# A change to a kernel

A Trainium2 kernel in raw Bass. Each change is traced through the code before it is run; then its result is given, and at the end why.

## The inputs

From the reference program:

~~~python
D_MODEL = 1024
BATCH = 1
SEQ = 512
DEPTH = 2
DEC_BATCH = 8
DEC_SEQ = 4
PAST_LEN = 256
PAGE_SIZE = 128
N_EVEN = (DEPTH + 1) // 2
N_ODD = DEPTH // 2
A_WIDTH = D_MODEL // 4
A_KERNEL = 3
DIL_GROUPS = ((128, 1), (512, 4), (2048, 16))
N_GROUPS_B = len(DIL_GROUPS)
HEADS_PER_GROUP = 4
HEAD_DIM = 64
B_QKV = N_GROUPS_B * HEADS_PER_GROUP * HEAD_DIM
B_OUT = HEADS_PER_GROUP * HEAD_DIM
IN_COLS = 3 * A_WIDTH + 3 * B_QKV
MIX_OUT = A_WIDTH + B_OUT
C_WIDTH = D_MODEL
C_KERNEL = 31
N_EXPERT_GROUPS = 4
EXPERTS_PER_GROUP = 8
N_EXPERTS = N_EXPERT_GROUPS * EXPERTS_PER_GROUP
TOP_K_IN_GROUP = 2
D_EXPERT = D_MODEL // 4
RMS_EPS = 1e-6
LN_EPS = 1e-5
NEG_INF = -1e30
kernel_name = "hybrid_shortconv_dilated_conformer_hmoe_step"
~~~

The reference program's inputs, by name, type and shape:

~~~text
x_prompt: float32 [1, 512, 1024]
x_sample: float32 [8, 4, 1024]
state_shortconv: float32 [1, 8, 2, 256]
cache_kv_w128: float32 [1, 8, 128, 2, 4, 64]
cache_kv_w512: float32 [1, 8, 256, 2, 4, 64]
cache_kv_w2048: float32 [1, 8, 256, 2, 4, 64]
state_conformer: float32 [1, 8, 30, 1024]
g_mix: float32 [2, 1024]
g_ffn: float32 [2, 1024]
g_final: float32 [1024]
w_in: float32 [1, 1024, 3072]
conv_a_w: float32 [1, 3, 256]
w_out: float32 [1, 512, 1024]
w_pw1: float32 [1, 1024, 2048]
b_pw1: float32 [1, 2048]
dw_w: float32 [1, 31, 1024]
dw_b: float32 [1, 1024]
ln_g: float32 [1, 1024]
ln_b: float32 [1, 1024]
w_pw2: float32 [1, 1024, 1024]
b_pw2: float32 [1, 1024]
w_router_group: float32 [2, 1024, 4]
b_router_group: float32 [2, 4]
w_router_expert: float32 [2, 1024, 32]
b_router_expert: float32 [2, 32]
w_gate: float32 [2, 32, 1024, 256]
w_up: float32 [2, 32, 1024, 256]
w_down: float32 [2, 32, 256, 1024]
~~~

## The kernel

This version passes the check below. Parts that the changes do not touch are left out, as marked.

~~~python
from contextlib import ExitStack
import concourse.bass as bass
import numpy as np
from concourse import mybir
F32 = mybir.dt.float32
BF16 = mybir.dt.bfloat16
I32 = mybir.dt.int32
ALU = mybir.AluOpType
ACT = mybir.ActivationFunctionType
AX = mybir.AxisListType
P = 128
D = 1024
KD = D // P
SEQ = 512
DEC_B, DEC_T = 8, 4
SAMPLES = DEC_B * DEC_T
TOK = SEQ + SAMPLES
# ... lines 18 to 44 left out
UP = SEQ + CK - 1
# ... lines 46 to 77 left out
A_ST = A_PT + 2 * 512
A_NB = A_YT + 4 * TOK
# ... lines 80 to 84 left out
PAIRS = [(kind, u, c) for c in range(2) for kind in range(2) for u in range(2)]
# ... lines 86 to 112 left out
def program(nc, x_in, w_mix0, kv_in, w_out, w_pw1, w_pw2, w_moe, smalls, consts, masks, rows, st_a, st_c,
            y_out, k_out, v_out, ua_p_out, ua_s_out, uc_p_out, uc_s_out):
    ctx = ExitStack()
    with ctx:
# ... lines 117 to 120 left out
        xn_dram = nc.dram_tensor("normed_rows", (TOK, D), F32, kind="Internal").ap()
        ys_dram = nc.dram_tensor("expert_outputs", (4 * TOK, 512), F32, kind="Internal").ap()
        spare_dram = nc.dram_tensor("spare_rows", (JOB, 32), F32, kind="Internal").ap()
        ring = sb("ring", [P, SLOTS, SLOT])
        X = sb("X", [P, TILES, D])
# ... lines 126 to 140 left out
        psum = ctx.enter_context(nc.psum_tensor("psum", [P, 8, 512], F32))
# ... lines 142 to 186 left out
        s_done = sem("s_done")
        max_ready = sem("max_ready")
        exp_done = sem("exp_done")
# ... lines 190 to 281 left out
        sc = [[view(A_SC + 1024 * b + 512 * hh, 512) for hh in range(2)] for b in range(2)]
        pT = [view(A_PT + 512 * b, 512) for b in range(2)]
        stt = view(A_ST, 64, "p (s k t h) -> p s k t h", s=2, k=2, t=4)
        moved = view(A_NB, 256)
        shares = view(A_NB + 256, 96)
# ... lines 287 to 347 left out
        def tiles_of(call):
            return list(enumerate(ODD_ORDER if call % 2 else range(TILES)))
# ... lines 350 to 402 left out
        def spans(n):
            kind, u, _ = PAIRS[n]
            ends = (P, 3 * P) if kind == 0 and u == 0 else (2 * P, 4 * P)
            return [(2 * u, 0, ends[0]), (2 * u + 1, ends[0], ends[1])]
        @block.sync
        def _(sp):
            def tokens_in(i):
                sp.dma_start(X[0:ROWS[i], i, :], x_in[P * i:P * i + ROWS[i], :]).then_inc(tile_in[i], 16)
# ... lines 411 to 519 left out
            sp.dma_start(uc_p_out, cu[:, :, SEQ:UP]).then_inc(outs_done, 16)
# ... lines 521 to 528 left out
        def _(pool):
# ... lines 530 to 542 left out
            for g in range(GROUPS):
                for r in range(2):
                    for hh in range(2):
                        for bb in range(2):
                            src = qkT[64 * hh:64 * hh + 64, 2 * g + r, SEQ:TOK].rearrange(
                                "p (q b i) -> p q b i", q=4, b=2)[:, :, bb, :]
                            c = 16 * bb + 4 * (2 * r + hh)
                            dst = qbd[64 * hh:64 * hh + 64, g, r, :, :].rearrange(
# ... lines 551 to 663 left out
            for c in range(KD):
# ... lines 665 to 667 left out
                rows_ = cs[:, c, :, :]
                windows = bass.AP(rows_.tensor, rows_.offset, [rows_.ap[0], [US, DEC_B], [1, DEC_T], [1, CK]])
# ... lines 670 to 682 left out
        def _(act):
            links = [0]
            def link(ins):
                links[0] += 1
                ins.then_inc(act_link, 1)
                act.wait_ge(act_link, links[0])
            def norm(call):
                act.wait_ge(stats_set, 1)
                nc.scalar.activation(stat[:, 1, 7:8], eps[:, 0:1], ACT.Sqrt)
                for s, i in tiles_of(call):
# ... lines 693 to 703 left out
                        t.then_inc(spread_kept, 1)
                    wait_residual(act, call, s, i)
                    link(nc.scalar.activation(xn[0:r, :], X[0:r, i, :], ACT.Square,
                                              accum_out=stat[0:r, 0, i:i + 1]))
                    nc.scalar.activation(stat[0:r, 1, i:i + 1], stat[0:r, 0, i:i + 1], ACT.Sqrt, scale=1.0 / D,
                                         bias=eps[0:r, 0:1]).then_inc(root_ready, 1)
                    if call < 4:
                        act.wait_ge(inv_ready, TILES * call + s + 1)
                        nc.scalar.activation(xn[0:r, :], X[0:r, i, :], ACT.Copy,
                                             scale=stat[0:r, 2, i:i + 1]).then_inc(xn_ready, 1)
                    if call % 2:
                        act.wait_ge(xn_ready, TILES * call + s + 1)
                        act.dma_start(xn_dram[P * i:P * i + r, :], xn[0:r, :]).then_inc(moe.xn_out[s % 2], 16)
            norm(0)
            def copy_pair(q):
                scale = SCALE if q < 2 else 1.0
                act.wait_ge(half_product, product(q, "p1"))
                nc.scalar.activation(of_pair(q, 0, 1), psum[:, mix_bank(q, "p1"), 0:HALF], ACT.Copy, scale=scale
                                     ).then_inc(mix_copied, 1)
                act.wait_ge(half_product, product(q, "p5"))
                nc.scalar.activation(of_pair(q, 1, 1), psum[:, mix_bank(q, "p5"), 0:HALF], ACT.Copy, scale=scale
                                     ).then_inc(mix_copied, 1)
            for m in range(23):
                b = proj_bank(m)
                if m == 20:
                    act.wait_ge(ss_max, 1)
                    nc.scalar.activation(ps, ps, ACT.Exp, bias=vec[:, 0:1], accum_out=vec[:, 1:2]).then_inc(ss_exp, 1)
                if 19 <= m <= 20:
                    continue
                if 2 <= m < 12:
                    if m % 2 == 0:
                        copy_pair(m // 2 - 1)
                    if m == 11:
                        act.wait_ge(proj_kept, 12)
                        act.dma_start(k_out, qkT[:, 6:12, :]).then_inc(outs_done, 16)
                    continue
                act.wait_ge(proj_done, m + 1)
                if m == 16:
                    for q in range(4):
                        t = nc.scalar.activation(vS[0:SAMPLES, 4, 192 * q:192 * q + 192],
                                                 psum[32 * q:32 * q + 32, b, 0:192], ACT.Copy)
                        if q < 3:
                            link(t)
                    t.then_inc(proj_kept, 1)
                    continue
                if 12 <= m < 16:
                    link(nc.scalar.activation(vS[:, m - 12, 0:256], psum[:, b, 0:256], ACT.Copy))
                    nc.scalar.activation(vS[:, m - 12, 256:768], psum[:, b + 1, :], ACT.Copy).then_inc(proj_kept, 1)
                    continue
                dst = qkT[:, m, :] if m < 12 else (aIn[:, m - 17, :] if m < 19 else gB[:, m - 21, :])
                nc.scalar.activation(dst.rearrange("p (h t) -> p h t", h=2), psum[:, b:b + 2, 0:HALF],
                                     ACT.Copy, scale=SCALE if m < 6 else 1.0).then_inc(proj_kept, 1)
                if m == 17:
                    act.wait_ge(proj_kept, 17)
                    act.dma_start(v_out[0:SEQ, 0:256].rearrange("(i p) c -> p i c", p=P), vS[:, 0:4, 0:256]
                                  ).then_inc(outs_done, 16)
                    act.dma_start(v_out[0:SEQ, 256:768].rearrange("(p r) c -> p r c", r=4), vS[:, 0:4, 256:768]
                                  ).then_inc(outs_done, 16)
                    act.dma_start(v_out[SEQ:TOK, :], vS[0:SAMPLES, 4, :]).then_inc(outs_done, 16)
            act.wait_ge(u_made, 6)
            act.dma_start(ua_p_out, uP[:, :, SEQ:SEQ + 2]).then_inc(outs_done, 16)
            act.dma_start(ua_s_out, uS[:, :, :, 4:6]).then_inc(outs_done, 16)
# ... lines 766 to 775 stand in the diff
                if n == 0:
                    act.wait_ge(samples_turned, 1)
                    nc.scalar.activation(view(A_PTC, 384), psum[:, 6, 0:384], ACT.Copy).then_inc(ss_kept, 1)
                    nc.scalar.activation(view(A_PTC + 384, P, parts=64), psum[0:64, 6, 384:512], ACT.Copy
                                         ).then_inc(ss_kept, 1)
                    nc.scalar.activation(view(A_PTN, 384, parts=32), psum[0:32, 7, 0:384], ACT.Copy
                                         ).then_inc(ss_kept, 1)
                if n == 3:
# ... lines 784 to 795 stand in the diff
                nc.scalar.activation(g4, g4, ACT.Exp).then_inc(moe.exps, 1)
                act.wait_ge(moe.shifts, 2 * n + 2)
                nc.scalar.activation(vec[:, 30:35], vec[:, 25:30], ACT.Exp).then_inc(moe.exps, 1)
                nc.scalar.activation(vec[:, 62:63], eps[:, 0:1], ACT.Silu)
                act.sem_inc(ex[n].kept, 1)
                act.wait_ge(moe.jobs, n + 1)
                def silu(it, u, first):
                    act.wait_ge(moe.gu_done, MSLOTS * it + (EXPERTS * n + u + 1))
                    if not first or u:
                        act.wait_ge(moe.act_ready, MSLOTS * it + (EXPERTS * n + u))
                    nc.scalar.activation(sg, psum[:, u % 2, 0:P], ACT.Silu).then_inc(moe.sg_ready, 1)
                def keep_y(it, u, first):
                    b = u % 3
                    act.wait_ge(moe.down_done, MSLOTS * it + (EXPERTS * n + u + 1))
                    if not first or u >= 3:
                        act.wait_ge(moe.y_out[b], 32 * it + 16 * (n * len(range(b, EXPERTS, 3)) + u // 3))
                    nc.scalar.activation(yj[b], psum[:, 4 + u % 2, :], ACT.Copy).then_inc(moe.y_kept, 1)
                def further(it, u):
                    def count(what):
                        return act.value_load(jt[0:1, bass.ds(MSLOTS * it + (EXPERTS * what + u), 1)],
                                                min_val=0, max_val=MORE)
                    chunks = count(0)
                    with act.If(chunks > 0):
                        before = count(1)
                        with act.Fori(0, chunks) as c:
                            act.wait_ge(ex[n].gu, before + c + 1)
                            nc.scalar.activation(more_act(n, 0), psum[:, 6, 0:P], ACT.Silu).then_inc(ex[n].sg, 1)
                            act.wait_ge(ex[n].out, 16 * (before + c) + 16)
                            act.sem_inc(moe.seen, 1)
                            act.wait_ge(ex[n].down, before + c + 1)
                            nc.scalar.activation(ye, psum[:, 6, :], ACT.Copy).then_inc(ex[n].kept, 1)
                def body(it, first, jobs):
                    for u in range(jobs):
                        if later(first, u):
                            further(it, u - 1)
                        silu(it, u, first)
                        if later(first, u):
                            keep_y(it, u - 1, first)
                over_experts(act, body)
                further(EXPERTS // MSLOTS, EXPERTS % MSLOTS - 1)
                keep_y(EXPERTS // MSLOTS, EXPERTS % MSLOTS - 1, False)
                if n == 1:
                    act.dma_start(gfin, rows[1:2, :].to_broadcast([P, D])).then_inc(row_in, 16)
                further_chunks, before_last = (act.value_load(jt[0:1, o:o + 1], min_val=0, max_val=MORE)
                                               for o in (EXPERTS - 1, 2 * EXPERTS - 1))
                for b in range(3):
                    act.wait_ge(moe.y_out[b], 16 * (n + 1) * len(range(b, EXPERTS, 3)))
                act.wait_ge(ex[n].out, 16 * (before_last + further_chunks) + 16)
                act.sem_inc(moe.all_out, 1)
            act.wait_ge(outs_done, 16 * 6)
            norm(1)
            experts(0)
            norm(2)
            def keep_sconv(c):
                act.wait_ge(sconv_summed, c + 1)
                out = cT[:, c, SEQ:TOK]
                nc.scalar.activation(out, out, ACT.Identity, bias=sv[:, V_DWB + c:V_DWB + c + 1]
                                     ).then_inc(sconv_kept, 1)
            def keep_parts(n):
                act.wait_ge(part_done, n + 1)
                if n:
                    act.wait_ge(pe_conv_done, n)
                nc.scalar.activation(parts, psum[:, 4:8, :], ACT.Copy).then_inc(part_kept, 1)
            def keep_pe_conv(n):
                c = PE_CONV[n]
                act.wait_ge(pe_conv_done, n + 1)
                nc.scalar.activation(cT[:, c, 0:SEQ], psum[:, 4, :], ACT.Identity,
                                     bias=sv[:, V_DWB + c:V_DWB + c + 1]).then_inc(pe_conv_kept, 1)
            def first_tap(c):
                act.wait_ge(u_ready, c + 1)
                nc.scalar.activation(cT[:, c, 0:SEQ], cu[:, c, 0:SEQ], ACT.Identity,
# ... lines 867 to 893 left out
            for h, (lo, hi) in enumerate(LN_PART):
# ... lines 895 to 907 left out
        def _(dve):
            links = [0]
            def link(ins):
                links[0] += 1
                ins.then_inc(dve_link, 1)
                dve.wait_ge(dve_link, links[0])
# ... lines 914 to 919 left out
            def norm(call, update):
                hT = hT_of(call)
                ahead = call == 2
                order = [i for _, i in tiles_of(call)]
# ... lines 924 to 948 left out
            def norm_and_route(call, done):
                n = call // 2
                logits, pick_group, pick_first, pick_second, places = routing(n)
                def update(s, h):
                    i = ODD_ORDER[s]
                    r = ROWS[i]
                    cols = slice(512 * h, 512 * h + 512)
                    if call == 3 and h == 0:
                        link(nc.vector.tensor_tensor(X[0:r, i, :], X[0:r, i, :], brow[0:r, :], ALU.add))
# ... lines 958 to 963 left out
                    nc.vector.tensor_tensor(X[0:r, i, cols], X[0:r, i, cols], src, ALU.add).then_inc(x_half, 1)
# ... lines 965 to 1052 left out
                dve.wait_ge(half_product, product(q, "p6"))
                add_product(of_pair(q, 0, 1), "p6", q, of_pair(q, 0, 1))
                dve.wait_ge(mix_summed, summed(f"u2_{q}"))
                add_product(of_pair(q, 1, 0), "p7", q, of_pair(q, 0, 1))
                dve.wait_ge(mix_copied, 2 * q + 2)
                dve.wait_ge(mix_summed, summed(f"u3_{q}"))
                t5 = of_pair(q, 1, 1)
                mix("u4", of_pair(q, 0, 1), of_pair(q, 0, 1), t5, ALU.add)
                mix("c22", t5, t5, of_pair(q, 1, 0), ALU.add)
                dve.wait_ge(mix_summed, summed(f"c22_{q}"))
                add_product(of_pair(q, 1, 0), "p4", q, of_pair(q, 1, 0))
                if q < 4:
                    sum_of("s2", q + 1)
                dve.wait_ge(half_product, product(q, "p3"))
                add_product(of_pair(q, 0, 1), "p3", q, of_pair(q, 0, 1))
                dve.wait_ge(mix_summed, summed(f"c12_{q}"))
                dve.sem_inc(proj_kept, 2)
                if q < 4:
                    sum_of("s4", q + 1)
            for c in range(2):
                b = proj_bank(19 + c)
                dve.wait_ge(proj_done, 20 + c)
                dve.wait_ge(proj_kept, 18 + c)
                if c == 0:
                    dve.wait_ge(state_a_in, 16)
                    dve.wait_ge(pool_link, 1)
                nc.vector.tensor_tensor(uP[:, c, 2:2 + HALF], psum[:, b, 0:HALF], aIn[:, c, 0:HALF],
                                        ALU.mult).then_inc(u_made, 1)
                nc.vector.tensor_tensor(uP[:, c, 2 + HALF:2 + SEQ], psum[:, b + 1, 0:SEQ - HALF],
                                        aIn[:, c, HALF:SEQ], ALU.mult).then_inc(u_made, 1)
                nc.vector.tensor_tensor(
                    uS[:, c, :, 2:6], psum[:, b + 1, SEQ - HALF:HALF].rearrange("p (b t) -> p b t", b=DEC_B),
                    aIn[:, c, SEQ:TOK].rearrange("p (b t) -> p b t", b=DEC_B), ALU.mult).then_inc(u_made, 1)
            dve.wait_ge(sample_products, 1)
            link(nc.vector.tensor_tensor(ps[:, 0:CACHED], psum[:, 6, 0:CACHED], cst[:, C_SM:C_SM + CACHED], ALU.add))
            link(nc.vector.tensor_tensor(ps[:, CACHED:544], psum[:, 7, 0:96], cst[:, C_SM + CACHED:C_SM + 544],
                                         ALU.add))
            nc.vector.tensor_reduce(vec[:, 0:1], ps, AX.X, ALU.max, negate=True).then_inc(ss_max, 1)
            dve.wait_ge(ss_exp, 1)
            link(nc.vector.reciprocal(vec[:, 2:3], vec[:, 1:2]))
            nc.vector.tensor_scalar(ps, ps, vec[:, 2:3], None, ALU.mult).then_inc(ss_norm, 1)
            nc.vector.tensor_reduce(fold, ident.rearrange("p (g c) -> p c g", g=4), AX.X, ALU.add
                                    ).then_inc(fold_made, 1)
            def short_tap(c, j):
                yp = yT[:, c, 0:SEQ]
                ys = yT[:, c, SEQ:TOK].rearrange("p (b t) -> p b t", b=DEC_B)
                w = sv[:, V_CA + 3 * c + j:V_CA + 3 * c + j + 1]
                for dst, src in ((yp, uP[:, c, j:j + SEQ]), (ys, uS[:, c, :, j:j + 4])):
                    if j == 0:
                        link(nc.vector.tensor_scalar(dst, src, w, None, ALU.mult))
                    else:
                        link(nc.vector.scalar_tensor_tensor(out=dst, in0=src, scalar=w, in1=dst,
                                                            op0=ALU.mult, op1=ALU.add))
            def short_gate(c):
                nc.vector.tensor_tensor(yT[:, c, :], yT[:, c, :], gB[:, c, :], ALU.mult).then_inc(ya_made, 1)
            def keep_samples():
                dve.wait_ge(samples_turned, 2)
                for r in range(2):
                    for hh in range(2):
                        for bb in range(2):
                            c = P * (2 * bb + r)
                            src = psum[64 * hh:64 * hh + 64, 7, c:c + P].rearrange("p (q c) -> p q c", q=4)
                            o = 16 * bb + 4 * (2 * r + hh)
# ... lines 1116 to 1134 stand in the diff
                    dve.wait_ge(pt_done, 2 * n + hh + 1)
                    if n:
                        dve.wait_ge(o_done, n)
                    nc.vector.tensor_copy(pT[hh][:, 0:w], psum[:, 2 + hh, 0:w]).then_inc(pt_kept, 1)
            dve.wait_ge(u_made, 6)
            for n in range(8):
                maxima(n, 0)
                maxima(n, 1)
                if n:
                    keep_turned(n - 1)
                if n == 4:
                    keep_samples()
                if n % 4 < 3:
                    short_tap(n // 4, n % 4)
                else:
                    dve.wait_ge(proj_kept, 21)
                    short_gate(n // 4)
            keep_turned(7)
            dve.wait_ge(exp_done, 32)
            dve.wait_ge(stats_moved, 1)
            picked = moved[:, 0:128].rearrange("p (a r h) -> p a r h", a=8, r=4)
            other = moved[:, 128:160].rearrange("p (i s h) -> p i s h", i=4, s=2)
            least = shares[:, 32:48].rearrange("p (t h) -> p t h", t=4)
            total = shares[:, 48:64].rearrange("p (t h) -> p t h", t=4)
            part = shares[:, 0:32].rearrange("p (k t h) -> p k t h", k=2, t=4)
            mass = shares[:, 64:96].rearrange("p (k t h) -> p k t h", k=2, t=4)
            link(nc.vector.tensor_tensor(picked, psum[:, 0, 0:128].rearrange("p (a r h) -> p a r h", a=8, r=4),
                                         bcast(cst[:, C_MOD:C_MOD + 4][:, None, :, None], [P, 8, 4, 4]), ALU.mult))
            link(nc.vector.tensor_reduce(moved[:, 128:160].rearrange("p (a h) -> p a h", a=8),
                                         picked.rearrange("p a r h -> p a h r"), AX.X, ALU.add))
            link(nc.vector.tensor_tensor(least, stt[:, 0, 0, :, :], other[:, :, 0, :], ALU.min))
            link(nc.vector.tensor_tensor(part[:, 0, :, :], least, stt[:, 0, 0, :, :], ALU.subtract))
            nc.vector.tensor_tensor(part[:, 1, :, :], least, other[:, :, 0, :], ALU.subtract).then_inc(max_ready, 1)
            dve.wait_ge(exp_done, 33)
            link(nc.vector.tensor_tensor(mass[:, 0, :, :], part[:, 0, :, :], stt[:, 1, 0, :, :], ALU.mult))
            link(nc.vector.tensor_tensor(mass[:, 1, :, :], part[:, 1, :, :], other[:, :, 1, :], ALU.mult))
            link(nc.vector.tensor_tensor(total, mass[:, 0, :, :], mass[:, 1, :, :], ALU.add))
            link(nc.vector.reciprocal(total, total))
            dve.wait_ge(qbd_made, 27)
            by_pair = share_rows.rearrange("p (t c k x) -> p c k t x", t=4, c=2, k=2)
            for c in range(2):
                mine = slice(2 * c, 2 * c + 2)
                nc.vector.tensor_tensor(by_pair[:, c, :, :, 0:2], part[:, :, :, mine],
                                        bcast(total[:, None, :, mine], [P, 2, 4, 2]), ALU.mult
                                        ).then_inc(share_ready, 1)
            dve.wait_ge(share_spread, 1)
            nc.vector.tensor_copy(share_cols, psum[:, 1, :]).then_inc(share_ready, 1)
            for c in range(2):
                y = yT[:, 2 + c, 0:SEQ]
                near, far = (view(A_SC + 1024 * c + 512 * k, 512) for k in range(2))
                dve.wait_ge(share_spread, c + 2)
                dve.wait_ge(o_copied, c + 1)
                dve.wait_ge(o_done, 8)
                link(nc.vector.tensor_tensor(y, psum[:, SHARE_BANK[2 * c], :], near, ALU.mult))
                link(nc.vector.tensor_tensor(
                    pT[c].rearrange("p (j r) -> p j r", r=4),
                    psum[:, SHARE_BANK[2 * c + 1], :].rearrange("p (j r) -> p j r", r=4),
                    far.rearrange("p (r j) -> p j r", r=4), ALU.mult))
                nc.vector.tensor_tensor(y, y, pT[c], ALU.add).then_inc(o_kept, 1)
            def combine(n):
                def update(i):
                    r = ROWS[i]
                    if i == 0:
# ... lines 1198 to 1200 left out
                    for k in range(2):
# ... lines 1202 to 1205 left out
                        nc.vector.scalar_tensor_tensor(out=X[0:r, i, :], in0=yg[i][0:r, D * k:D * k + D],
                                                       scalar=cw[0:r, ODD_ORDER.index(i), k:k + 1],
                                                       in1=X[0:r, i, :],
# ... lines 1209 to 1211 left out
            def routing(n):
# ... lines 1213 to 1241 left out
                def red(out, a, op):
                    link(nc.vector.tensor_reduce(out, a, AX.X, op))
# ... lines 1244 to 1282 left out
                def shares():
# ... lines 1284 to 1291 left out
                def places():
# ... lines 1293 to 1340 left out
                    shares()
                def tables(lo, hi):
# ... lines 1343 to 1347 left out
                    for e in range(2):
                        half = slice(64 * e, 64 * e + 64)
# ... lines 1350 to 1418 left out
            def glu(c):
# ... lines 1420 to 1429 left out
                link(nc.vector.scalar_tensor_tensor(out=cu[:, c, CK - 1 + HALF:UP], in0=psum[:, b + 1, 0:SEQ - HALF],
                                                    scalar=ba, in1=s[:, HALF:SEQ], op0=ALU.add, op1=ALU.mult))
                nc.vector.scalar_tensor_tensor(
                    out=cs[:, c, :, CK - 1:US], in1=s[:, SEQ:TOK].rearrange("p (b t) -> p b t", b=DEC_B),
                    in0=psum[:, b + 1, SEQ - HALF:HALF].rearrange("p (b t) -> p b t", b=DEC_B),
                    scalar=ba, op0=ALU.add, op1=ALU.mult).then_inc(u_ready, 1)
            def conv(c, lo, hi):
                out = cT[:, c, 0:SEQ]
# ... lines 1438 to 1440 left out
                for j in range(lo, hi):
                    w = sv[:, V_DW + CK * c + j:V_DW + CK * c + j + 1]
                    src = cu[:, c, j:j + SEQ]
# ... lines 1444 to 1449 left out
            def sample_sums(c):
                dve.wait_ge(sconv_made, c + 1)
                nc.vector.tensor_reduce(cT[:, c, SEQ:TOK].rearrange("p (b t) -> p b t", b=DEC_B), win[c % 2],
                                        AX.X, ALU.add).then_inc(sconv_summed, 1)
# ... lines 1454 to 1459 left out
            for h, (lo, hi) in enumerate(LN_PART):
# ... lines 1461 to 1465 left out
            for h, (lo, hi) in enumerate(LN_PART):
# ... lines 1467 to 1484 left out
            for i in range(TILES):
# ... lines 1486 to 1490 left out
                nc.vector.scalar_tensor_tensor(out=view(D * i, D, parts=r), in0=X[0:r, i, :],
# ... lines 1492 to 1494 left out
        def _(pe):
            mm, tr = nc.tensor.matmul, nc.tensor.transpose
            pe.wait_ge(ident_in, 16)
            def turn(call, s, halves=(0, 1)):
# ... lines 1499 to 1502 left out
                for h in halves:
# ... lines 1504 to 1508 left out
                    for k in range(4):
                        cols = slice(P * (4 * h + k), P * (4 * h + k) + P)
                        t = tr(psum[:, turn_bank(call, s, h), P * k:P * k + r],
                               X[0:r, i, cols] if call % 2 else xn_of(call, s, i)[0:r, cols], ident[0:r, 0:r])
                    t.then_inc(turned, 1)
            def stay_warm(times, bank=0):
                for _ in range(times):
# ... lines 1516 to 1537 left out
            def sample_scores():
# ... lines 1539 to 1550 left out
                for g in range(GROUPS):
                    for bb in range(2):
                        for r in range(2):
                            for q in range(4):
                                t = mm(psum[32 * q:32 * q + 32, 7, 32 * g:32 * g + 32], qbd[:, g, r, 2 * q + bb, :],
                                       qkT[:, 6 + 2 * g + r, SEQ:TOK], start=bb + r == 0, stop=bb + r == 2,
# ... lines 1557 to 1594 left out
            for m in range(23):
                b = proj_bank(m)
                if 2 <= m < 12:
                    if m in (2, 6):
                        pe.wait_ge(dense_w[m // 6], 16)
                    if m % 2 == 0:
                        pair_products(m // 2 - 1)
                    continue
                if m == 21:
                    sample_scores()
                chunk = 0 if m < 6 else 1 if m < 12 else 2 if m < 17 else 3
                if m in (2, 6, 12, 17):
                    pe.wait_ge(dense_w[chunk], 16)
                if m >= 3:
                    p = m - 3
                    if m == 12:
                        pe.wait_ge(mix_summed, summed("u3_4"))
                    else:
                        pe.wait_ge(proj_kept, 12 if m < 15 else min(p + 1, 19) if p < 21 else p - 1)
                    if p in (19, 20):
                        pe.wait_ge(u_made, 3 * (p - 18))
                w = ring[:, chunk, :].rearrange("p (k c) -> p k c", k=KD)
                if m == 16:
                    for k in range(KD):
                        for q in range(4):
                            t = mm(psum[32 * q:32 * q + 32, b, 0:192], hT[:, k, SEQ:TOK],
                                   w[:, k, 192 * q:192 * q + 192], start=k == 0, stop=k == KD - 1,
                                   tile_position=(0, 32 * q))
                elif 12 <= m < 16:
                    i = m - 12
                    for k in range(KD):
                        mm(psum[:, b, 0:256], hT[:, k, P * i:P * i + P], w[:, k, 0:256], start=k == 0, stop=k == KD - 1)
                    for k in range(KD):
                        t = mm(psum[:, b + 1, :], hT[:, k, i:SEQ:4], w[:, k, 256:768], start=k == 0, stop=k == KD - 1)
                else:
                    for h in range(1 if m < 2 else 0, 2):
                        t = proj_half(m, h)
                t.then_inc(proj_done, 11 if m == 12 else 1)
            def sample_turns():
                pe.wait_ge(ss_norm, 1)
                for t_, (rows_, _) in enumerate(VT):
                    tr(psum[0:rows_, 6, P * t_:P * t_ + P], ps[:, P * t_:P * t_ + rows_], ident)
                for g in range(GROUPS):
                    t = tr(psum[0:32, 7, P * g:P * g + P], ps[:, CACHED + 32 * g:CACHED + 32 * g + 32], ident)
                t.then_inc(samples_turned, 1)
            def sample_outs(bb):
                pe.wait_ge(ss_kept, 3)
                for s_, (rows_, g) in enumerate([(SAMPLES, g) for g in range(GROUPS)] + VT):
                    for q in range(4):
                        new = s_ < GROUPS
                        w = view((A_PTN if new else A_PTC) + P * (s_ if new else s_ - GROUPS) + 32 * q, 32, parts=rows_)
                        v = vS[0:SAMPLES, 4, 256 * g:256 * g + 256] if new else v_of(2 * q + bb)[0:rows_, s_ - GROUPS, :]
                        t = mm(psum[32 * q:32 * q + 32, 6, 256 * bb:256 * bb + 256], w, v, start=s_ == 0,
                               stop=s_ == GROUPS + 3, tile_position=(0, 32 * q))
                if bb:
                    t.then_inc(sample_products, 1)
            def sample_outs_turned():
                pe.wait_ge(so_sum, 1)
                for c in range(4):
                    t = tr(psum[:, 7, P * c:P * c + P], view(A_OS + P * c, P), ident)
                t.then_inc(samples_turned, 1)
            def scores(n):
                kind, _, c = PAIRS[n]
# ... lines 1658 to 1666 stand in the diff
                    for g in range(1 + kind):
                        m = 2 * (g + kind) + c
                        q = slice(t_, SEQ, 4) if kind else slice(P * t_, P * t_ + P)
                        keys = slice(t_, SEQ, 4) if kind else slice(P * t_ + P - (hi - lo), P * t_ + P)
                        for hh in range(2):
                            rows_ = slice(64 * hh, 64 * hh + 64)
# ... lines 1673 to 1685 stand in the diff
                        t = tr(psum[:, 2 + hh, P * b:P * b + P], sc[n % 2][hh][:, P * b:P * b + P], ident)
                    t.then_inc(pt_done, 1)
            def weighted(n):
                kind, _, c = PAIRS[n]
                pe.wait_ge(pt_kept, 2 * n + 2)
                if n == 0:
                    pe.wait_ge(u_made, 6)
                if n == 4:
                    pe.wait_ge(so_kept, 8)
                for t_, lo, hi in spans(n):
                    for b, at in enumerate(range(lo, hi, P)):
                        tile_, g = (t_, 1 + b) if kind else (t_ + 1 - (hi - at) // P, 0)
                        for hh in range(2):
                            v = 256 * g + 64 * (2 * c + hh)
                            t = mm(psum[64 * hh:64 * hh + 64, 4 + 2 * c + kind, P * t_:P * t_ + P],
                                   vS[:, tile_, v:v + 64], pT[hh][:, at:at + P], start=b == 0, stop=at + P == hi)
                t.then_inc(o_done, 1)
            scores(0)
            for n in range(8):
                if n == 3:
                    sample_outs_turned()
                if n < 7:
                    scores(n + 1)
                if n == 0:
                    sample_turns()
                turned_scores(n)
                if n:
# ... lines 1713 to 1719 stand in the diff
            for i in range(4):
# ... lines 1721 to 1726 stand in the diff
                for k in range(blocks):
                    if call == 3:
                        pe.wait_ge(swish_done, k + 1)
                    for q in range(4):
                        t = mm(psum[32 * q:32 * q + 32, b, 0:256], src[:, k, SEQ:TOK],
                               weights(k, q // 2)[:, 256 * (q % 2):256 * (q % 2) + 256],
                               start=k == 0, stop=k == blocks - 1, tile_position=(0, 32 * q))
                t.then_inc(done, 1)
            pe.wait_ge(later_w[2], 32)
            pe.wait_ge(ya_made, 2)
            pe.wait_ge(so_kept, 8)
            project_samples(1, 2, yT, 4, out_weights, wo_done)
            pe.wait_ge(share_ready, 2)
            for t_ in range(4):
                t = tr(psum[:, 1, P * t_:P * t_ + P], share_rows[:, P * t_:P * t_ + P], ident)
            t.then_inc(share_spread, 1)
            pe.wait_ge(share_ready, 3)
            pe.wait_ge(qbd_made, 27)
            for g in range(4):
                if g == 3:
                    pe.wait_ge(spread_kept, 1)
                rows_ = slice(32 * g, 32 * g + 32)
                t = mm(psum[:, SHARE_BANK[g], :], spread_of[rows_, :], share_cols[rows_, :], start=True, stop=True,
                       tile_position=(32 * g, 0))
                if g % 2:
                    t.then_inc(share_spread, 1)
            def project(call, src, blocks, weights, done, after_first=None):
                n = call // 2
                for s, i in tiles_of(call):
                    r, b = ROWS[i], 2 * (s % 2)
                    if s >= 2:
                        pe.wait_ge(x_half, 10 * n + 2 * (s - 2) + 2)
                    if s == 0 and call == 3:
                        project_samples(call, b, src, blocks, weights, done)
                        after_first()
                    for h in range(2 if s else 0):
                        for k in range(blocks):
                            if call == 3 and s == 3 and h == 0:
                                pe.wait_ge(swish_done, KD + k + 1)
                            if h and k == blocks // 2:
                                router(call, s - 1)
                                if s == TILES - 1:
                                    turn(call, s, (0,))
                            t = mm(psum[0:r, b + h, :], src[:, k, P * i:P * i + r], weights(k, h),
                                   start=k == 0, stop=k == blocks - 1)
                        t.then_inc(done, 1)
                        if h == 0:
                            if s == 1 and call == 3:
                                pe.wait_ge(std_ready, 2)
                            turn(call, s - 1)
                turn(call, TILES - 1, (1,))
                router(call, TILES - 1)
            def router(call, s):
                n, i = call // 2, ODD_ORDER[s]
                r = ROWS[i]
                pe.wait_ge(rw_made, n + 1)
                for k in range(KD):
                    if k % 4 == 0:
                        pe.wait_ge(hT_ready, 10 * call + 2 * s + 1 + k // 4)
                    o = V_RW + 64 * (KD * n + k)
                    t = mm(psum[0:r, 4, 36 * s:36 * s + 36], turned_tile(s)[:, k, 0:r], sv[:, o:o + 36],
                           start=k == 0, stop=k == KD - 1)
                t.then_inc(moe.logits, 1)
# ... lines 1790 to 1794 left out
            def experts(n):
# ... lines 1796 to 1827 left out
                def turn_rows(it, v, first=False):
# ... lines 1829 to 1831 left out
                    rows_ = xg[v % 3].rearrange("t (d k) -> t k d", k=KD)
                    for k in range(KD):
                        o = P * (k % 4)
                        t = tr(psum[:, 3 + 4 * (k // 4), o:o + P], rows_[:, k, :], ident)
# ... lines 1836 to 1853 left out
                def turn_more_rows(chunk):
                    pe.wait_ge(ex[n].rows, 16 * chunk + 16)
                    pe.sem_inc(moe.seen, 1)
                    rows_ = xe.rearrange("t (d k) -> t k d", k=KD)
                    for k in range(KD):
                        t = tr(psum[:, 7, JOB * k:JOB * k + JOB], rows_[:, k, :], ident[0:JOB, 0:JOB])
# ... lines 1860 to 1950 left out
            def conv_parts(n):
# ... lines 1952 to 1956 left out
                for j in range(CK):
                    s = j % 4
                    for i in range(4):
                        t = mm(psum[32 * s:32 * s + 32, 4 + i, :], diags(n)[32 * i:32 * i + 32, j, :],
                               cu[32 * i:32 * i + 32, c, j:j + SEQ], start=j < 4, stop=j >= CK - 4,
# ... lines 1962 to 1970 left out
            def mean(k):
                wait_conv(pe, k)
                for h, (lo, hi) in enumerate(LN_PART):
# ... lines 1974 to 2051 left out
def kernel(**inputs):
# ... lines 2053 to 2057 left out
    arrays["x_in"] = cat([a["x_prompt"].reshape(SEQ, D), a["x_sample"].reshape(SAMPLES, D)])
# ... lines 2059 to 2064 left out
    for b in range(DEC_B):
        o = KV * (b % 3)
        for g, c in enumerate(caches):
# ... lines 2068 to 2072 left out
        v = [c[b, :, 1].reshape(KEYS[g], 256) for g, c in enumerate(caches)]
        for t, part in enumerate((v[0], v[1][0:P], v[1][P:], v[2])):
# ... lines 2075 to 2111 left out
    args = [nc.dram_tensor(n, v.shape, F32, kind="ExternalInput").ap() for n, v in arrays.items()]
    args += [nc.dram_tensor("out_" + n, s, F32, kind="ExternalOutput").ap() for n, s in outs.items()]
# ... lines 2114 to 2117 left out
    prompt, new = kv[0:SEQ], kv[SEQ:].reshape(DEC_B, DEC_T, 2, 3, 4, HD)
    p_kv = [con(prompt[SEQ - n:, :, g])[None, None] for g, n in enumerate((128, SEQ, SEQ))]
    s_kv = [con(new[:, :, :, g])[None] for g in range(3)]
    return (y[0:SEQ].reshape(1, SEQ, D), y[SEQ:].reshape(DEC_B, DEC_T, D),
# ... lines 2122 to 2125 left out
~~~

## The check

Each version is built for the chip and then run in the instruction-level simulator with its race detector on. The run must end, and the outputs must be finite and agree with the reference within bounds. A version can fail by a data race, a semaphore race, a deadlock, NaN or inf, wrong values, a read of memory that it has not written, or a refusal by the build. The simulator fills memory that was never written with NaN and refuses most reads of bytes that still belong to an earlier tile.

## Change 1, to the kernel above

~~~diff
--- before.py
+++ after.py
@@ -766,10 +766,10 @@
             for n, (kind, _, c) in enumerate(PAIRS):
                 if n >= 2:
                     act.wait_ge(pt_done, 2 * n - 2)
-                for hh in range(2):
-                    h = 2 * c + hh
-                    act.wait_ge(max_ready, 2 * n + hh + 1)
-                    for t, lo, hi in spans(n):
+                for j, (t, lo, hi) in enumerate(spans(n)):
+                    act.wait_ge(max_ready, 2 * n + j + 1)
+                    for hh in range(2):
+                        h = 2 * c + hh
                         nc.scalar.activation(sc[n % 2][hh][:, lo:hi], psum[:, hh, lo:hi], ACT.Exp,
                                              bias=stt[:, 0, kind, t, h:h + 1],
                                              accum_out=stt[:, 1, kind, t, h:h + 1]).then_inc(exp_done, 1)
@@ -784,12 +784,13 @@
                     act.wait_ge(sample_products, 2)
                     nc.scalar.activation(view(A_OS, 512), psum[:, 6, :], ACT.Copy).then_inc(so_sum, 1)
             for c in range(2):
+                if c:
+                    act.wait_ge(max_ready, 17)
+                    nc.scalar.activation(shares[:, 0:32], shares[:, 0:32], ACT.Exp).then_inc(exp_done, 1)
                 act.wait_ge(o_done, 4 * c + 4)
                 act.wait_ge(pt_done, 2 * c + 14)
                 nc.scalar.activation(view(A_SC + 1024 * c, 1024, "p (k q) -> p k q", k=2),
                                      psum[:, 4 + 2 * c:6 + 2 * c, :], ACT.Copy).then_inc(o_copied, 1)
-            act.wait_ge(max_ready, 17)
-            nc.scalar.activation(shares[:, 0:32], shares[:, 0:32], ACT.Exp).then_inc(exp_done, 1)
             def experts(n):
                 act.wait_ge(moe.shifts, 2 * n + 1)
                 g4 = view(M_EXPS, 20)
@@ -1116,19 +1117,12 @@
                             dst = yT[64 * hh:64 * hh + 64, 2 + r, SEQ:TOK].rearrange(
                                 "p (q b t) -> p q b t", q=4, b=2)[:, :, bb, :]
                             nc.vector.tensor_copy(dst, src[:, :, o:o + 4]).then_inc(so_kept, 1)
-            def maxima(n, hh):
-                kind, u, c = PAIRS[n]
-                h = 2 * c + hh
-                dve.wait_ge(s_done, 2 * n + hh + 1)
-                if (kind, u) == (0, 0):
-                    link(nc.vector.tensor_reduce(stt[:, 0, 0, 0, h:h + 1], psum[:, hh, 0:P], AX.X, ALU.max,
-                                                 negate=True))
-                    nc.vector.tensor_reduce(stt[:, 0, 0, 1, h:h + 1], psum[:, hh, P:3 * P], AX.X, ALU.max,
-                                            negate=True).then_inc(max_ready, 1)
-                else:
-                    nc.vector.tensor_reduce(stt[:, 0, kind, 2 * u:2 * u + 2, h],
-                                            psum[:, hh, :].rearrange("p (t k) -> p t k", t=2),
-                                            AX.X, ALU.max, negate=True).then_inc(max_ready, 1)
+            def maxima(n, j):
+                kind, _, c = PAIRS[n]
+                t, lo, hi = spans(n)[j]
+                dve.wait_ge(s_done, 2 * n + j + 1)
+                nc.vector.tensor_reduce(stt[:, 0, kind, t, 2 * c:2 * c + 2], psum[:, 0:2, lo:hi], AX.X, ALU.max,
+                                        negate=True).then_inc(max_ready, 1)
             def keep_turned(n):
                 w = spans(n)[1][2]
                 for hh in range(2):
@@ -1658,9 +1652,10 @@
                 if n == 0:
                     pe.wait_ge(masks_made, 2)
                     pe.wait_ge(proj_kept, 20)
-                else:
-                    pe.wait_ge(exp_done, 4 * n)
-                for t_, lo, hi in spans(n):
+                for j, (t_, lo, hi) in enumerate(spans(n)):
+                    if n:
+                        first_alone = j == 0 and hi <= spans(n - 1)[0][2]
+                        pe.wait_ge(exp_done, 4 * n - 2 if first_alone else 4 * n)
                     o = (P if kind == 0 else 3 * P) + 2 * P - (hi - lo)
                     for hh in range(2):
                         mm(psum[:, hh, lo:hi], mb[:, 0:P], mb[:, o:o + hi - lo], start=True, stop=False)
@@ -1673,13 +1668,12 @@
                             out = psum[:, hh, lo + P * g:lo + P * g + P] if kind else psum[:, hh, lo:hi]
                             t = mm(out, qkT[rows_, m, q], qkT[rows_, 6 + m, keys], start=False, stop=g == kind,
                                    tile_position=(64 * hh, 0))
-                            if g == kind and t_ % 2:
-                                t.then_inc(s_done, 1)
+                    t.then_inc(s_done, 1)
             def turned_scores(n):
                 if n == 0:
                     pe.wait_ge(proj_kept, 21)
                 for hh in range(2):
-                    pe.wait_ge(exp_done, 4 * n + 2 * hh + 2)
+                    pe.wait_ge(exp_done, 4 * n + 3 + hh)
                     if n:
                         pe.wait_ge(pt_kept, 2 * n + hh - 1)
                     for b in range(spans(n)[1][2] // P):
@@ -1713,7 +1707,6 @@
                     weighted(n - 1)
                 if n in (1, 2):
                     sample_outs(n - 1)
-            weighted(7)
             last = stt.rearrange("p s k t h -> p s k (t h)")[:, :, 1, :]
             pe.wait_ge(exp_done, 32)
             pe.wait_ge(qbd_made, 25)
@@ -1721,6 +1714,7 @@
                 t = mm(psum[:, 0, 32 * i:32 * i + 32].rearrange("p (s x) -> p s x", s=2), perm[:, P * i:P * i + P], last,
                        start=True, stop=True)
             t.then_inc(stats_moved, 1)
+            weighted(7)
             def out_weights(k, h):
                 return ring[:, 3, D * k + 512 * h:D * k + 512 * h + 512]
             def project_samples(call, b, src, blocks, weights, done):
~~~

### Trace

1. Hunks in order.
 - ACT, pair loop: loops swapped to span `j` outside, `hh` inside; wait `max_ready >= 2n+j+1`; banks 0 and 1, `sc`, `stt`, `exp_done`.
 - ACT, tail: the Exp of `shares[:, 0:32]` and its wait `max_ready >= 17` move between the two `o_copied` copies.
 - DVE `maxima(n, j)`: one reduce over `psum[:, 0:2, lo:hi]` into `stt[:, 0, kind, t, 2c:2c+2]`.
 - PE `scores`: wait per span, `exp_done >= 4n-2` or `4n`; `s_done` now increments once per span.
 - PE `turned_scores`: wait `4n+3+hh`.
 - PE tail: `weighted(7)` moves behind the four `perm` matmuls and `stats_moved`.

2. Pair numbers. `PAIRS` gives n=0 (0,0,0), 1 (0,1,0), 2 (1,0,0), 3 (1,1,0), then the same with c=1. `spans(0)` = (0,0,128),(1,128,384), as for n=4; the others have 0:256 and 256:512. Each pair makes 4 Exps, so `exp_done` ends at 4n+4; eight pairs make 32. `maxima` increments `max_ready` twice per pair, 16 in all, and the DVE subtraction makes 17. These match the unchanged waits for 32 and 17.

3. Is `turned_scores` early? The Exps for n now go j0h0 (4n+1), j0h1 (4n+2), j1h0 (4n+3), j1h1 (4n+4). The transpose of `sc[n%2][0]` needs both spans of head 0: 4n+3. Head 1 needs 4n+4. `4 * n + 3 + hh` gives exactly these. For reuse, ACT at n=2 waits `pt_done >= 2`, at n=7 for 12; both heads of pair n-2 have then been transposed. This closes.

4. Is the new reduce legal and complete? Input [P,2,w] over X gives [P,2], and the output slice has two elements. It has one PSUM tensor input and writes fp32 SBUF. For n=0, j=0 it writes the maxima of t=0, heads 0 and 1; j=1 those of t=1. ACT reads `stt[:, 0, kind, t, h:h+1]` after `max_ready >= 2n+j+1`, the increment of precisely that span. It spans banks 0 and 1, but the limit of one bank is for matmul outputs. This closes.

5. Can `scores(n)` overwrite bytes still awaited? At n=1, hi=256 > 128, so it waits for 4. At n=2, 256 <= 256, so it waits for 6: pair 1's first-span Exps are both complete, and columns 256:512 stay. At n=4, hi=128 <= 256, wait 14; its second span 128:384 waits for 16. At n=5, 256 > 128, wait 20. At n=7, wait 26, then 28. An Exp of a span follows the reduce of that span, so the DVE read is covered too. By bytes the reuse is ordered.

6. Is it ordered by bank? The Trainium skill's PSUM page says that two engines in one bank and quadrant at once collide even at disjoint columns, and that guards must go by bank × quadrant. Take n=2. PE passes `exp_done >= 6` and issues `mm(psum[:, hh, lo:hi], mb[:, 0:P], ..., start=True` into bank 0, columns 0:256, all partitions. ACT, after its sixth Exp, goes on to the seventh and eighth, reading `psum[:, 0, 256:512]` and `psum[:, 1, 256:512]` on all partitions. Only `exp_done >= 8` orders those reads before a PE write, and that wait comes ahead of the second span alone. So a PE write and an ACT read of bank 0 are unordered.

7. Does the same happen between PE and DVE inside one pair? For n=0, after span 0 PE does `t.then_inc(s_done, 1)` and with no wait at all begins span 1: `psum[:, 0, 128:384]` with `start=True`. DVE wakes at `s_done >= 1` and reduces `psum[:, 0:2, 0:128]`, banks 0 and 1. PE writes bank 0 at that moment. For n=1 the second span's wait is `exp_done >= 4`, already met before the first span was issued, so it does not hold PE back. At n=7 the wait is 28, pair 6's count, which again does not depend on `maxima(7, 0)`. Every pair has the overlap.

8. Did the earlier order have it? The earlier `s_done` came when `g == kind and t_ % 2`, at the last matmul of bank hh in the second span. Head 0's increment left only bank 1 writes, while `maxima(n, 0)` read bank 0. The next pair waited for `4 * n`, all Exps. Thus the removed grouping by head kept the engines in different banks, and the new grouping by span does not.

9. Are DVE and ACT also together? After `max_ready` reaches 2n+1, ACT reads banks 0 and 1 in the first span while DVE, given `s_done`, reads both banks in the second span. Nothing orders these two reads either. The skill page counts read against read as a collision as well.

10. Could `start=True` of span 1 spoil span 0's sums? It clears bits, not data. Span 0's groups have all matmuls issued before, and matmuls complete in order. Values survive apart from a collision.

11. Tail, deadlock? ACT's c=0 copy needs `o_done >= 4`, `pt_done >= 14`. Then it waits for `max_ready >= 17`. DVE gets there through `keep_turned(7)` (`pt_done` 16, `o_done` 7), `exp_done >= 32` and `stats_moved`. PE reaches `stats_moved` after `turned_scores(7)`, `weighted(6)` and `qbd_made >= 25`, with no wait on ACT's copies. `weighted(7)` then needs `pt_kept >= 16`, already supplied by `keep_turned(7)`. `exp_done` 33 follows. There is no cycle.

12. Tail, memory? The `perm` matmuls write bank 0 after 32 Exps; `weighted(7)` writes bank 7, since c=1 and kind=1. `pT` is overwritten only after `o_done >= 8`. DVE may now write `moved`, `shares` and `share_rows` during `weighted(7)`, which reads `vS` and `pT`. The placements of `vS` and `share_rows` are left out, so nothing is concluded there.

13. Weighing. Counts, bytes and operands hold. Steps 7 and 6 show unordered PE writes beside DVE and ACT reads of the same bank and quadrants, from the first pair on. A PSUM bank conflict counts as a race in the check. The forecast is a data race, first met in pair 0 between PE's second span and DVE's `maxima(0, 0)`. The remaining doubt is whether the detector works by bank or only by bytes.

Verdict before the run: it fails with a data race (chance of passing: 27 in 100).

### Result

The version failed with a data race.

~~~text
PsumBankConflict: PSUM bank conflict (core 0): DVE READ(psum) and the earlier PE WRITE(psum) both use PSUM bank 0, partitions 0-31, and nothing orders them: the earlier instruction is PE instruction #507 and engine DVE is only synchronized with PE instructions through #506.
Prior Instruction I-8707 :  PE Matmult out=[dt.float32@psum_set+128:[[4096, 128], [1, 256]]] in=[dt.bfloat16@mb_set+128:[[640, 128], [1, 256]], dt.bfloat16@mb_set:[[640, 128], [1, 128]]] start_tensor_calc=True stop_tensor_calc=False tile_size=(128, 128) tile_position=(0, 0) 
Current Instruction I-5309 : DVE TensorReduce wait:S[s_done]>=1 out=[dt.float32@ar_set+3968:[[19968, 128], [1, 2]]] in=[dt.float32@psum_set:[[4096, 128], [512, 2], [1, 128]]] op=AluOpType.max axis=AxisListType.X negate=True  update:S[max_ready]++1
~~~

## Trying a fix

Step 7 found this. The DVE TensorReduce with `wait:S[s_done]>=1` reads columns 0:128 of banks 0 and 1; PE Matmult #507 writes bank 0 from column 128, span 1's mask, while DVE knows PE only through #506. Steps 6 and 9 name the sibling overlaps.

~~~diff
--- before.py
+++ after.py
@@ -767,6 +767,6 @@
                 if n >= 2:
                     act.wait_ge(pt_done, 2 * n - 2)
-                for j, (t, lo, hi) in enumerate(spans(n)):
-                    act.wait_ge(max_ready, 2 * n + j + 1)
+                act.wait_ge(max_ready, 2 * n + 2)
+                for t, lo, hi in spans(n):
                     for hh in range(2):
                         h = 2 * c + hh
@@ -1121,5 +1121,5 @@
                 kind, _, c = PAIRS[n]
                 t, lo, hi = spans(n)[j]
-                dve.wait_ge(s_done, 2 * n + j + 1)
+                dve.wait_ge(s_done, 2 * n + 2)
                 nc.vector.tensor_reduce(stt[:, 0, kind, t, 2 * c:2 * c + 2], psum[:, 0:2, lo:hi], AX.X, ALU.max,
                                         negate=True).then_inc(max_ready, 1)
@@ -1653,8 +1653,7 @@
                     pe.wait_ge(masks_made, 2)
                     pe.wait_ge(proj_kept, 20)
-                for j, (t_, lo, hi) in enumerate(spans(n)):
-                    if n:
-                        first_alone = j == 0 and hi <= spans(n - 1)[0][2]
-                        pe.wait_ge(exp_done, 4 * n - 2 if first_alone else 4 * n)
+                else:
+                    pe.wait_ge(exp_done, 4 * n)
+                for t_, lo, hi in spans(n):
                     o = (P if kind == 0 else 3 * P) + 2 * P - (hi - lo)
                     for hh in range(2):
~~~

Banks 0 and 1 now pass from PE to DVE at `s_done` 2n+2, to ACT at `max_ready` 2n+2 and back to PE at `exp_done` 4n+4, so all three overlaps close. Totals stay 16, 16 and 32, with no cycle. The paired reduces, span-ordered Exps and moved tail remain. The main doubt is the tail, where `share_rows` may be written during `weighted(7)`, and left-out waits on these counts. Chance of passing: 82 in 100.

The patched version passed the check.

The run confirms that holding each hand-over of banks 0 and 1 for both spans ends the conflict, and that the moved tail passes beside it; the patched version was not run on a chip. The patch cures the fault. Each paired reduce reads both banks, and PE goes on from the first span to the second with no wait for DVE, so the reduce has to wait for both heads of both spans; and as DVE goes on to the second reduce with no wait for ACT, each Exp has to wait for both reduces. Only PE's wait for `4 * n` is one Exp more than its first write to bank 0 needs. This gives up the hand-over by span and the overlap by head that the kernel had before the change: DVE now reads neither bank while PE still writes the other. Left-out placements stay unread.

## Why change 1 failed

The rule is that of the Trainium skill's PSUM page: guard by bank × quadrant, not by address. Before the change the first `s_done` of a pair meant that a whole bank was finished, so PE went on in the other bank, and `exp_done` at `4 * n` kept the next pair's writes behind every Exp.

By the PSUM page a chip is harmed too when the two accesses overlap in time: `PSUM_COLLISION`, status 1004, and colliding reads mostly get wrong data (not run).

The trace in hindsight. The forecast was right. Step 7 decided it, on the PE and DVE overlap in pair 0. The result settles the doubt of step 13: the detector works by bank, since the two column ranges do not overlap.

Steps 6 and 9 name two further overlaps, PE against ACT and ACT against DVE (neither reported in the failing run). The patched version has neither, as all three engines wait for the whole pair. Step 11 rests on `qbd_made` increments in left-out lines, and step 12 leaves the placements open. The tail moves stand in the patched version, which clears them in the simulator.

To carry over. When a change regroups PSUM work from per bank to per column span, check each early semaphore release: if the producer goes on writing the same bank and quadrant while the consumer reads, they collide even at disjoint columns. The same holds for two engines that both only read that bank and quadrant at once.
